# A change to a kernel

A Trainium2 kernel in raw Bass. Each change is traced through the code before it is run; then its result is given, and at the end why.

## The inputs

From the reference program:

~~~python
D_MODEL = 1024
BATCH = 1
SEQ = 1024
DEPTH = 1
DEC_BATCH = 8
DEC_SEQ = 8
PAST_LEN = 8192
PAGE_SIZE = 128
BRANCH_W = D_MODEL // 2
S5_W = BRANCH_W
S5_GROUP = 16
S5_GROUPS = S5_W // S5_GROUP
S5_STATE = 64
S5_DT_MIN = 1e-3
S5_DT_MAX = 1e-1
RWKV_W = BRANCH_W
RWKV_HEAD = 64
RWKV_HEADS = RWKV_W // RWKV_HEAD
DECAY_RANK = 64
ICLR_RANK = 64
GN_EPS = 64e-5
POOL_W = BRANCH_W
POOL_WINDOWS = (2, 4, 8, 16)
POOL_GROUPS = len(POOL_WINDOWS)
POOL_GW = POOL_W // POOL_GROUPS
POOL_BUF = max(POOL_WINDOWS) - 1
N_BRANCH = 3
RWKV_SHIFT_W = 3 * RWKV_W + DECAY_RANK + ICLR_RANK
IN_SIZES = (S5_W, S5_W, RWKV_SHIFT_W, RWKV_W, POOL_W, POOL_W, N_BRANCH * D_MODEL)
IN_W = sum(IN_SIZES)
IN_SPLITS = tuple(int(o) for o in np.cumsum(IN_SIZES)[:-1])
RWKV_SPLITS = tuple(int(o) for o in np.cumsum((RWKV_W, RWKV_W, RWKV_W, DECAY_RANK)))
NORM_EPS = 1e-6
kernel_name = "hybrid_s5_rwkv7_pool_gated_decoder_step"
~~~

The reference program's inputs, by name, type and shape:

~~~text
x_prompt: float32 [1, 1024, 1024]
x_sample: float32 [8, 8, 1024]
state_s5_re: float32 [1, 8, 32, 64]
state_s5_im: float32 [1, 8, 32, 64]
state_rwkv: float32 [1, 8, 8, 64, 64]
state_shift: float32 [1, 8, 1664]
state_pool: float32 [1, 8, 15, 512]
norm_pre: float32 [1, 1024]
norm_post: float32 [1, 1024]
w_in: float32 [1, 1024, 7296]
s5_lam_re: float32 [1, 32, 64]
s5_lam_im: float32 [1, 32, 64]
s5_log_dt: float32 [1, 32]
s5_b_re: float32 [1, 32, 64, 16]
s5_b_im: float32 [1, 32, 64, 16]
s5_c_re: float32 [1, 32, 16, 64]
s5_c_im: float32 [1, 32, 16, 64]
s5_d: float32 [1, 512]
s5_w_glu: float32 [1, 512, 512]
rwkv_mu: float32 [1, 1664]
rwkv_w0: float32 [1, 512]
rwkv_w_w2: float32 [1, 64, 512]
rwkv_a0: float32 [1, 512]
rwkv_w_a2: float32 [1, 64, 512]
rwkv_k_k: float32 [1, 512]
rwkv_k_a: float32 [1, 512]
rwkv_r_k: float32 [1, 8, 64]
rwkv_gn_w: float32 [1, 512]
rwkv_gn_b: float32 [1, 512]
pool_w: float32 [1, 4, 128, 128]
pool_scale: float32 [1, 512]
w_up_s5: float32 [1, 512, 1024]
w_up_rwkv: float32 [1, 512, 1024]
w_up_pool: float32 [1, 512, 1024]
w_o: float32 [1, 1024, 1024]
~~~

## The kernel

This version passes the check below. Parts that the changes do not touch are left out, as marked.

~~~python
from contextlib import ExitStack
import numpy as np
import concourse.bass as bass
from concourse import mybir
ALU = mybir.AluOpType
ACT = mybir.ActivationFunctionType
AX = mybir.AxisListType
F32 = mybir.dt.float32
F32R = mybir.dt.float32r
P = 128
D = 1024
KT = D // P
SEQ = 1024
NB, NS = 8, 8
NT = SEQ + NB * NS
W = 512
WB = W // P
H, HD = 8, 64
C = 64
RB = 13
# ... lines 21 to 26 left out
TILES = SEQ // P
NIN = 57
B_S5X, B_S5Z, B_RW, B_RWZ, B_PLX, B_PLZ, B_GATE = 0, 4, 8, 21, 25, 29, 33
CH = [(0, 384), (384, 384), (768, 320)]
# ... lines 31 to 47 left out
    def __init__(self, eng, sem, base=0):
        self.eng, self.sem, self.base, self.n = eng, sem, base, 0
# ... lines 50 to 56 left out
XR = 5
def phase_start(nc, io, e):
    with nc.semaphore("ident_made") as made, nc.semaphore("eps_made") as eps, nc.Block() as block:
        @block.sync
        def _(sp):
            for t in range(XR):
                sp.dma_start(e.xt[:, t, :], io["x_prompt"][0, t * P:(t + 1) * P, :]).then_inc(e.x_loaded[t], 16)
                if t == 2:
                    sp.dma_start(e.gpre_row[:, :], io["norm_pre"].to_broadcast((P, D))).then_inc(e.g_loaded, 16)
            load_w(sp, io, e, 0)
        @block.gpsimd
        def _(pool):
            pool.memset(e.ident, 0.0).then_inc(made, 1)
            pool.wait_ge(made, 1)
            pool.affine_select(out=e.ident, in_=e.ident, compare_op=ALU.not_equal, fill=1.0, base=0, pattern=[[-1, P]],
                               channel_multiplier=1).then_inc(made, 1)
            pool.wait_ge(made, 2)
        @block.vector
        def _(dve):
            dve.memset(e.eps[:, 0:1], NORM_EPS).then_inc(eps, 1)
            dve.memset(e.eps[:, 1:2], GN_EPS).then_inc(eps, 1)
# ... lines 78 to 84 stand in the diff
        self.ps = ctx.enter_context(nc.psum_tensor("setup_ps", [P, 512], F32))
        self.ps2 = self.ps[:, HD:HD + RB * NB]
        self.loaded, self.masks, self.flipped, self.made = sem("setup_loaded"), sem("setup_masks"), sem("setup_flipped"), sem("setup_made")
    def sync(self, sp):
        io, e, rows, shift, loaded = self.io, self.e, self.rows, self.shift, self.loaded
# ... lines 90 to 92 left out
        for name, (at, k) in VAT.items():
            sp.dma_start(rows[at:at + k, :], vsrc[name][0].rearrange("(b p) -> b p", p=P)).then_inc(loaded, 16)
# ... lines 95 to 100 left out
        def select(out, base, pattern, mult, fill=0.0, op=ALU.is_ge):
# ... lines 102 to 141 left out
    def tensor(self, pe):
        e, rows, shift, ps, ps2, loaded, flipped = self.e, self.rows, self.shift, self.ps, self.ps2, self.loaded, self.flipped
        n_loads = len(VECS) + 3
        pe.wait_ge(loaded, 16 * n_loads)
        pe.transpose(ps[:, 0:NVEC], rows[:, :], e.ident[0:NVEC, 0:NVEC]).then_inc(flipped, 1)
# ... lines 147 to 149 left out
    def vector(self, dve):
        e, ps, ps2, flipped, made = self.e, self.ps, self.ps2, self.flipped, self.made
        ch = Chain(dve, made)
        dve.wait_ge(flipped, 1 + RB)
        ch.after(dve.tensor_copy(e.vec[:, :], ps[:, 0:NVEC]))
        ch.after(dve.tensor_copy(e.shiftT.rearrange("p r b -> p (r b)"), ps2[:, 0:RB * NB]))
        ch.wait()
        at = VAT["k_a"][0]
        ch.after(dve.tensor_scalar(e.one_minus_ka[:, :], e.vec[:, at:at + 4], -1.0, 1.0, ALU.mult, ALU.add))
# ... lines 159 to 165 stand in the diff
        junk = sb("junk", [P, D])
        ssum, root, rstd = sb("ssum", [P, 9]), sb("root", [P, 9]), sb("rstd", [P, 9])
        ps = [ctx.enter_context(nc.psum_tensor(f"hT{i}", [P, 512], F32)) for i in range(4)]
        sq_done, root_done, rs_done, xn_done, flipped, hi_done, lo_done = [sem(n) for n in (
            "sq_done", "root_done", "rs_done", "xn_done", "h_flipped", "hi_done", "lo_done")]
        tiles = [(t * P, P if t < TILES else NB * NS) for t in range(TILES + 1)]
        setup = Setup(nc, io, e, ctx)
        with nc.Block() as block:
            @block.sync
            def _(sp):
                for t, (at, n) in list(enumerate(tiles))[XR:]:
                    sp.wait_ge(xn_done, t - XR + 1)
                    sp.wait_ge(sq_done, t - XR + 1)
                    src = io["x_prompt"][0, at:at + n, :] if t < TILES else io["x_sample"].rearrange("b t d -> (b t) d")
                    sp.dma_start(xt[0:n, t % XR, :], src).then_inc(x_loaded[t % XR], 16)
                    if t < XR + 2:
                        load_w(sp, io, e, t - XR + 1)
                setup.sync(sp)
                e.par.sync(sp)
            @block.scalar
            def _(act):
                def hi(t):
                    at, n = tiles[t]
                    act.wait_ge(flipped, t + 1)
                    for q in range(2):
                        v = ps[2 * (t % 2) + q][:, :].rearrange("p (k t) -> p k t", k=4)[:, :, 0:n]
                        act.activation(e.h_hi[:, 4 * q:4 * q + 4, at:at + n], v, ACT.Copy).then_inc(hi_done, 1)
                def split(r):
                    act.wait_ge(e.w_loaded[r], 16)
                    act.activation(e.whi[r], e.wst[r], ACT.Copy).then_inc(e.w_hi, 1)
                def take(u):
                    act.wait_ge(e.p_mm, u + 1)
                    act.activation(chunked(e.proj_out[:, u, 1:1 + NT], 0, CH[0][1]), by_time(e.proj_ps[u][:, 0:CH[0][1]]), ACT.Copy).then_inc(e.p_ev, 1)
                for t, (at, n) in enumerate(tiles):
                    act.wait_ge(x_loaded[t % XR], 16 * (t // XR + 1))
                    if t:
                        act.wait_ge(sq_done, t)
                    act.activation(junk[0:n, :], xt[0:n, t % XR, :], ACT.Square, accum_out=ssum[0:n, t:t + 1]).then_inc(sq_done, 1)
                    act.wait_ge(sq_done, t + 1)
                    act.activation(root[0:n, t:t + 1], ssum[0:n, t:t + 1], ACT.Sqrt, scale=1.0 / D, bias=e.eps[0:n, 0:1]).then_inc(root_done, 1)
                    if t == 3:
                        split(0)
                    if t >= 2:
                        hi(t - 2)
                    if t in (5, 6):
                        split(t - 4)
                take(0)
                hi(TILES - 1)
                hi(TILES)
                take(1)
                take(2)
            @block.gpsimd
            def _(pool):
                def lo(r):
                    pool.wait_ge(e.w_hi, r + 1)
                    pool.tensor_tensor(e.wlo[r], e.wst[r], e.whi[r].bitcast(F32), ALU.subtract).then_inc(e.w_lo, 1)
                    pool.wait_ge(e.w_lo, r + 1)
                setup.gpsimd(pool, lo)
                lo(2)
            @block.vector
            def _(dve):
                def lo(t):
                    at, n = tiles[t]
                    for q in range(2):
                        dve.wait_ge(hi_done, 2 * t + q + 1)
                        v = ps[2 * (t % 2) + q][:, :].rearrange("p (k t) -> p k t", k=4)[:, :, 0:n]
                        dve.tensor_tensor(e.h_lo[:, 4 * q:4 * q + 4, at:at + n], v,
                                          e.h_hi[:, 4 * q:4 * q + 4, at:at + n].bitcast(F32), ALU.subtract).then_inc(lo_done, 1)
                dve.wait_ge(g_loaded, 16)
                for t, (at, n) in enumerate(tiles):
                    dve.wait_ge(root_done, t + 1)
                    dve.reciprocal(rstd[0:n, t:t + 1], root[0:n, t:t + 1]).then_inc(rs_done, 1)
                    dve.wait_ge(rs_done, t + 1)
                    if t >= 2:
                        dve.wait_ge(flipped, t - 1)
                    dve.scalar_tensor_tensor(out=xn[0:n, t % 2, :], in0=xt[0:n, t % XR, :], scalar=rstd[0:n, t:t + 1],
                                             in1=gpre_row[0:n, :], op0=ALU.mult, op1=ALU.mult).then_inc(xn_done, 1)
                    if t >= 2:
                        lo(t - 2)
                lo(TILES - 1)
                lo(TILES)
                setup.vector(dve)
            @block.tensor
            def _(pe):
                def first_unit(piece):
                    u, part = divmod(piece, PIECES)
                    if part == 0:
                        pe.wait_ge(lo_done, 2 * 3)
                        pe.wait_ge(e.w_lo, u + 1)
                    w = CH[0][1]
                    for k in range(2 * part, 2 * part + 2):
                        mm = split_mm(pe, e.proj_ps[u][:, 0:w], e.whi[u][:, k], e.wlo[u][:, k], e.h_hi[:, k, 0:w], e.h_lo[:, k, 0:w], k == 0, k == KT - 1)
                    if part == PIECES - 1:
                        mm.then_inc(e.p_mm, 1)
                done = 0
                for t, (at, n) in enumerate(tiles):
                    pe.wait_ge(xn_done, t + 1)
                    if t >= 2:
                        pe.wait_ge(lo_done, 2 * (t - 1))
                    for k in range(KT):
                        mm = pe.transpose(ps[2 * (t % 2) + k // 4][:, (k % 4) * P:(k % 4) * P + n],
                                          xn[0:n, t % 2, k * P:(k + 1) * P], e.ident[0:n, 0:n])
                    mm.then_inc(flipped, 1)
                    for piece in range(done, UNITS_AFTER[t]):
                        first_unit(piece)
                    done = UNITS_AFTER[t]
                setup.tensor(pe)
# ... lines 273 to 285 left out
def split_mm(pe, out, whi, wlo, xhi, xlo, first, last):
    pe.matmul(out, whi, xhi, start=first, stop=False)
    pe.matmul(out, whi, xlo, start=False, stop=False)
    return pe.matmul(out, wlo, xhi, start=False, stop=last)
# ... lines 290 to 293 left out
        at = 0
# ... lines 295 to 309 left out
class MakeParams:
    LOADS = 17
    def __init__(self, nc, io, ctx, room_a, room_b, room_c):
        sem = lambda n: ctx.enter_context(nc.semaphore(n))
        sb = lambda n, s, d=F32: ctx.enter_context(nc.sbuf_tensor(n, s, d))
        self.io = io
        self.tile = sb("par_tile", [P, S5Params.SIZE])
        self.v = S5Params(self.tile)
        at = 2 * G * GC
# ... lines 319 to 330 left out
        io = self.io
# ... lines 332 to 367 left out
        tt, ts = dve.tensor_tensor, dve.tensor_scalar
# ... lines 369 to 465 left out
def phase_project(nc, io, e):
# ... lines 467 to 469 left out
    with ExitStack() as ctx:
        sem = lambda n: nc.alloc_semaphore(name=n)
        sb = lambda n, s, d=F32: ctx.enter_context(nc.sbuf_tensor(n, s, d))
        wst, whi, wlo, w_loaded, hi_done, lo_done = e.wst, e.whi, e.wlo, e.w_loaded, e.w_hi, e.w_lo
        out, ps = e.proj_out, e.proj_ps
        Q = [ctx.enter_context(nc.psum_tensor(f"s5_ps{i}", [P, 512], F32)) for i in range(5)]
        stored = [sem(f"p_stored{i}") for i in range(R)]
        mm_done, ev_done, zero = e.p_mm, e.p_ev, sem("p_zero")
# ... lines 478 to 482 left out
        par.ps, par.c_ps = Q[0:2], Q[2:4]
# ... lines 484 to 509 left out
        with nc.Block() as block:
# ... lines 511 to 557 left out
            def _(pool):
# ... lines 559 to 610 left out
            def _(dve):
# ... lines 612 to 692 left out
            def _(pe):
# ... lines 694 to 782 left out
            def _(act):
# ... lines 784 to 844 left out
N_UNITS = N_FILL * 3
GLU0 = N_UNITS
UP0 = N_UNITS + 3 * WB
def pieces(i, stage_name):
    at = HEAD["end"] + i * BEFORE["end"]
# ... lines 850 to 852 left out
UP_WEIGHTS = ("w_up_s5", "w_up_rwkv", "w_up_pool")
UPS = [(br, m, c) for br in range(3) for m in range(KT) for c in range(3)]
# ... lines 855 to 860 stand in the diff
    def __init__(self, e, i, prompt):
        self.i, self.prompt = i, prompt
        self.T = P if prompt else NB * NS
        self.halves = (0, 1) if prompt else (0,)
        self.turned = slice(0, P) if prompt else slice(C, P)
# ... lines 866 to 869 left out
        self.step = C if prompt else NS
    def fv(self, t):
        return t[:, 0:4 * self.T].rearrange("p (b t) -> p b t", b=4)
def phase_rwkv(nc, io, e):
    with ExitStack() as ctx:
        sem = lambda n: nc.alloc_semaphore(name=n)
        sb = lambda n, s, d=F32: ctx.enter_context(nc.sbuf_tensor(n, s, d))
        wst, whi, wlo, stage = e.fw, e.fw_hi, e.fw_lo, sb("f_out", [P, 3, CH[0][1]])
        fps = [ctx.enter_context(nc.psum_tensor(f"f_ps{i}", [P, 512], F32)) for i in range(2)]
        fw_loaded = [sem(f"fw_loaded{i}") for i in range(2)]
        f_stored = [sem(f"f_stored{i}") for i in range(3)]
        fw_hi, fw_lo, f_mm, f_free = sem("fw_hi"), sem("fw_lo"), sem("f_mm"), sem("f_bank_free")
        tiles = ExitStack()
        sb = lambda n, s, d=F32: tiles.enter_context(nc.sbuf_tensor(n, s, d))
# ... lines 884 to 888 left out
        sg, av, cs, pr, pi, kk0, sq, nr, kk, kf, bonus, y_tile = (fm(n) for n in (
# ... lines 890 to 903 left out
        s0t = pm_all[:, RB * P:RB * P + NB * 4 * HD].rearrange("p (x b k) -> p x b k", x=NB, k=HD)
# ... lines 905 to 908 left out
        zo = kk.rearrange("p (z q s) -> p z q s", z=2, s=NS)
        s_new = s0_rows.rearrange("p x b k -> p (x b k)").rearrange("p (b x k) -> p b x k", b=4, x=NB)
        tiles.close()
        sb = lambda n, s, d=F32: ctx.enter_context(nc.sbuf_tensor(n, s, d))
        EX, ES_ = BUF + SEQ, BUF + NS
        act_y, u5, acc = e.early[:, WB:KT], e.early[:, KT + WB:2 * KT], e.early[:, KT:2 * KT]
# ... lines 915 to 921 stand in the diff
        sb("gap0", [P, 80])
        ux, usx = sb("pool_ext", [P, 2, EX]), sb("pool_ext_s", [P, WB, NB, ES_])
        tail_s = sb("pool_tail_s", [P, WB, NB * BUF])
        sb("gap1", [P, 416])
        uy, uz = sb("branch_y", [P, 2, NT]), sb("branch_z", [P, 2, NT])
        with nc.sbuf_tensor("prompt_rows", [P, 2 * W], F32) as rows2:
            rows_p, st_rows = rows2[0:BUF, 0:W], rows2[0:HD, W:2 * W].rearrange("v (h k) -> v h k", k=HD)
        sums, ssums = sb("pool_sum", [P, 2, EX]), sb("pool_ssum", [P, 2, NB, ES_])
        pooled = sb("pooled", [P, NT])
        shift_rows, rows_s = sb("shift_rows_new", [1 + NB, RB * P]), sb("pool_rows_s", [NB * BUF, W])
        yh, yl = e.m_hi[:, 0:WB], e.m_hi[:, WB:KT]
        hi_of = (e.h_hi[:, 0:WB], yh, e.h_hi[:, 0:WB])
        lo_of = (e.h_hi[:, WB:KT], yl, e.h_hi[:, WB:KT])
        (y5_loaded, w5_loaded, z5_loaded, gelu, u_made, out5, hi5, lo5, r_prod, r_hi, r_lo, gated, summed, m_hi, m_lo,
# ... lines 936 to 941 stand in the diff
        scr = lambda b0, k, a, b: e.scratch[b0:b0 + k, :, a:b].rearrange("b p t -> p b t")
        def w_count(g):
            return 16 * (g // 2) if g < N_FILL else 16 * (N_FILL // 2 - 1) + 32 * ((g - N_FILL) // 2 + 1)
        Q = [ctx.enter_context(nc.psum_tensor(f"q{i}", [P, 512], F32)) for i in range(6)]
        ev = {n: sem("r_" + n) for n in (
            "raw_loaded", "pm", "shift", "tanh", "lora_mm", "gates", "sq", "ssq_mm", "floor", "root", "cs", "decay", "kf", "feat",
            "bonus", "turned", "turned_sb", "prod_mm", "t_init", "tm_mm", "tm_sb", "prod_sb", "abm", "abm0", "x_mm", "x_sb",
            "tx_mm", "tmn", "xt_mm", "ttn", "y_mm", "y_sb", "z0_mm", "w_sb", "tw_mm", "nz_sb", "s1_mm", "s_sb", "o0_mm",
            "o0_sb", "o_mm", "cen", "gsq", "gvar", "groot", "on", "on_mm", "y_out", "y_stored",
            "s0_loaded", "s0_mm", "s0_sb", "ar_sb", "zo_mm", "zo_sb", "zo2_mm", "s0d", "vzm", "up_mm", "s_new", "so_mm", "so_sb", "so_out")}
        v = e.vec
        def vb(name, T, blocks=None):
            at, k = VAT[name]
            return v[:, at:at + k].rearrange("p (b o) -> p b o", o=1).to_broadcast((P, k, T))
# ... lines 956 to 959 left out
        def half(x, par):
            return x.rearrange("p (b o) t -> p b o t", o=2)[:, :, par]
# ... lines 962 to 967 stand in the diff
        def bank_free(n):
            before = [k for k in range(n) if up_bank(k) == up_bank(n)]
            return before[-1] + 1 if before else 0
        with nc.Block() as block:
            @block.sync
            def _(sp):
                def load_w(g):
                    if g >= 2:
                        sp.wait_ge(fw_lo, g - 1)
                    if g >= N_FILL:
                        br, m0 = divmod(2 * (g - N_FILL), KT)
                        for j in range(2):
                            sp.dma_start(wst[:, g % 2, WB * j:WB * j + WB], io[UP_WEIGHTS[br]][0].rearrange("(k p) (m n) -> m p k n", p=P, n=P)[m0 + j]).then_inc(fw_loaded[g % 2], 16)
                        return
                    b = FILL_BLOCKS[g]
                    sp.dma_start(wst[:, g % 2], io["w_in"][0, :, b * P:(b + 1) * P].rearrange("(k p) m -> p k m", p=P)).then_inc(fw_loaded[g % 2], 16)
# ... lines 984 to 998 left out
                    sp.dma_start(e.y_scr[1, :, :, i * P:i * P + n], y_tile[:, 0:4 * n].rearrange("p (b t) -> p b t", b=4)).then_inc(ev["y_stored"], 16)
# ... lines 1000 to 1019 left out
                for g in range(n):
# ... lines 1021 to 1026 left out
                    if g == n - 1:
# ... lines 1028 to 1032 left out
                        sp.dma_start(u5, scr(B_S5Z, WB, 1, 1 + NT)).then_inc(z5_loaded, 16)
# ... lines 1034 to 1041 left out
                for q in range(3, N_UP):
# ... lines 1043 to 1045 left out
                    if q == 12:
                        sp.wait_ge(taken, 7)
                        sp.dma_start(e.outs["p_shift"][0], shift_rows[0:1, :]).then_inc(stored, 16)
                        sp.dma_start(e.outs["s_shift"][0], shift_rows[1:1 + NB, :]).then_inc(stored, 16)
# ... lines 1050 to 1055 stand in the diff
            @block.gpsimd
            def _(pool):
                def lo(g):
                    pool.wait_ge(fw_hi, g + 1)
                    pool.tensor_tensor(wlo[:, g % 2], wst[:, g % 2], whi[:, g % 2].bitcast(F32), ALU.subtract).then_inc(fw_lo, 1)
# ... lines 1061 to 1106 left out
            def _(act):
# ... lines 1108 to 1125 left out
                def gates(t):
# ... lines 1127 to 1132 left out
                    for b in range(4):
                        for q, (dst, name) in enumerate(((sg, "w0"), (av, "a0"))):
                            at = VAT[name][0] + b
                            act.activation(fv(dst)[:, b], Q[(0, 3)[q]][:, b * T:(b + 1) * T], ACT.Sigmoid,
                                           bias=v[:, at:at + 1]).then_inc(ev["gates"], 1)
# ... lines 1138 to 1149 left out
                def body(t):
# ... lines 1151 to 1171 left out
                    for q, bank in enumerate((4, 5, 0)):
                        act.wait_ge(ev["turned"], i * 3 + (q + 1))
                        if t.prompt:
                            d, rows = (vt, bCt, kCt)[q], slice(0, P)
                        else:
                            d, rows = (vz, kCs, kCs)[q], (slice(0, T), slice(T, P), slice(0, T))[q]
# ... lines 1178 to 1193 left out
                    for c in t.halves:
                        evacuate(f"W{c}")
                        rows = slice(C * c, C * c + C) if t.prompt else slice(T, P)
# ... lines 1197 to 1257 left out
                def load_pool_gate(g):
                    if g >= 2:
                        act.wait_ge(p_lo, g - 1)
                    else:
                        act.wait_ge(r_lo, g + 3)
                    act.dma_start(uz[:, g % 2], e.scratch[B_PLZ + g, :, 1:1 + NT]).then_inc(yz_loaded[g % 2], 16)
                def branch_high(b):
                    act.wait_ge(r_prod, b + 1)
                    act.activation(yh[:, b], uy[:, b % 2], ACT.Copy).then_inc(r_hi, 1)
                def up_high(g):
                    act.wait_ge(f_mm, UP0 + PAIR * (g - N_FILL - 1))
                    hi(g)
                def pool_high(g):
                    act.wait_ge(f_mm, UP0 + 3 * KT)
                    act.wait_ge(p_out, 3 * (g + 1))
                    act.activation(hi_of[2][:, g], uy[:, g % 2], ACT.Copy).then_inc(p_hi, 1)
# ... lines 1274 to 1279 stand in the diff
                    elif q < 5:
                        r = (q - 1) * 4
                        n = min(4, RB - r) * P
                        act.activation(shift_rows[:, r * P:r * P + n], Q[(4, 5, 3, 4)[q - 1]][0:1 + NB, 0:n], ACT.Copy).then_inc(taken, 1)
                    elif q == 5:
                        act.activation(rows_p, Q[5][0:BUF, :], ACT.Copy).then_inc(taken, 1)
                    else:
                        act.activation(rows_s[:, :], Q[3][0:NB * BUF, :], ACT.Copy).then_inc(taken, 1)
# ... lines 1288 to 1310 left out
                for b in range(3 * KT):
# ... lines 1312 to 1325 left out
                        if g < 2:
                            load_pool_gate(g + 2)
# ... lines 1328 to 1335 stand in the diff
                ch = Chain(dve, ch_sem)
                tt = dve.tensor_tensor
                def shift(t, part):
                    i, T = t.i, t.T
                    pm, cur = pms[i % 2][:, :, 0:T], raw[:, :, 1:P + 1] if t.prompt else raw[:, :, 0:T]
                    if part == 0:
                        dve.wait_ge(ev["raw_loaded"], i * 16 + 16)
                        if t.prompt:
                            tt(pm, raw[:, :, 0:P], cur, ALU.subtract).then_inc(ev["shift"], 2)
                        else:
                            c4 = cur.rearrange("p r (b s) -> p r b s", s=NS)
                            d4 = pm.rearrange("p r (b s) -> p r b s", s=NS)
                            tt(d4[:, :, :, 1:NS], c4[:, :, :, 0:NS - 1], c4[:, :, :, 1:NS], ALU.subtract).then_inc(ev["shift"], 1)
                            tt(d4[:, :, :, 0], e.shiftT, c4[:, :, :, 0], ALU.subtract).then_inc(ev["shift"], 1)
                    elif part < 3:
                        rs = (slice(0, 7), slice(7, RB))[part - 1]
# ... lines 1352 to 1401 left out
                def body(t):
# ... lines 1403 to 1416 left out
                    rows, rs = slice(0, T), t.turned
# ... lines 1418 to 1597 left out
                def up(n):
                    br, m, c = UPS[n]
                    at, w = CH[c]
                    dve.wait_ge(f_mm, UP0 + n + 1)
                    dve.wait_ge(g_loaded[c], 16 * (n // 3 + 1))
                    a, p = acc[:, m, at:at + w], up_banks[up_bank(n)][:, 0:w]
                    if br == 0:
                        tt(a, p, stage[:, c, 0:w], ALU.mult).then_inc(gated, 1)
                    else:
                        tt(gu[:, n % 2, 0:w], p, stage[:, c, 0:w], ALU.mult).then_inc(gated, 1)
                        dve.wait_ge(gated, n + 1)
                        tt(a, a, gu[:, n % 2, 0:w], ALU.add).then_inc(summed, 1)
                        dve.wait_ge(summed, n + 1 - 3 * KT)
                def pool_zero():
                    pch.after(dve.memset(ux[:, :, 0:BUF], 0.0))
                    for g, w in enumerate(WIN):
                        pch.after(dve.memset(inv[:, g, :], 1.0 / w))
                    pch.wait()
                    for pos in range(BUF):
# ... lines 1617 to 1622 stand in the diff
                keys(first)
                decay_sums(first)
# ... lines 1625 to 1630 left out
                for b in range(3 * KT):
                    for c in range(3):
                        up(3 * b + c)
                    if b == 0:
# ... lines 1635 to 1637 left out
                        dve.tensor_copy(tail9[:, :, :], tail[:, :, 0:1 + NB * NS:NS]).then_inc(tails, 1)
# ... lines 1639 to 1671 left out
                    if b == 11:
                        pool_scale(2)
# ... lines 1674 to 1679 stand in the diff
                one = dict(start=True, stop=True)
                def sample_state():
# ... lines 1682 to 1686 left out
                    rows = s0_rows.rearrange("p x b k -> p (x b) k")
                    for r, bank in enumerate((0, 3, 4, 5)):
# ... lines 1689 to 1736 left out
                def up(n):
# ... lines 1738 to 1742 left out
                    if n < 3:
                        pe.wait_ge(f_free, UP0 + 2)
                        pe.wait_ge(lo5, c + 1)
                    if bank_free(n):
                        pe.wait_ge(gated, bank_free(n))
# ... lines 1748 to 1752 left out
                    if n == 6 * KT:
                        pe.wait_ge(p_lo, WB)
                    for k in range(WB):
                        kk_ = WB * (m % 2) + k
# ... lines 1757 to 1762 stand in the diff
                    return mm
                def turn_old():
# ... lines 1765 to 1798 left out
                def body(t):
# ... lines 1800 to 1843 left out
                    for n in range(t.levels):
# ... lines 1845 to 1869 left out
                        for q in range(2):
# ... lines 1871 to 1873 left out
                            for h in range(4 * q, 4 * q + 4):
# ... lines 1875 to 1877 left out
                                for c in t.halves:
                                    xt = quad(XTB[q], 1 - c, 1 - c, (h % 4) * C, xm, tt_, h, **one)
# ... lines 1880 to 1888 left out
                    def to_state(c, l, r, fresh):
                        for b in range(4):
                            for par in (0, 1):
                                h, rows = 2 * b + par, slice(C * c, C * c + C)
# ... lines 1893 to 2020 left out
                for b in range(3 * KT):
# ... lines 2022 to 2026 left out
                    if b in (2, 3):
# ... lines 2028 to 2127 stand in the diff
    dram = lambda n, s: nc.dram_tensor(n, s, F32).ap()
    e.scratch = dram("projected", (NIN, P, NT + 1))
    e.y_scr = dram("y_branches", (3, P, WB, NT))
    e.u5_scr = dram("s5_u_chunks", (P, WB, L5, J5))
    e.y5_scr = dram("s5_y_chunks", (P, WB, L5, J5))
    with ExitStack() as ctx:
        sb = lambda n, s, d=F32: ctx.enter_context(nc.sbuf_tensor(n, s, d))
        e.ident = sb("ident", [P, P])[:, :]
        e.vec = sb("vec", [P, NVEC])
        e.eps = sb("eps", [P, 2])
# ... lines 2138 to 2143 stand in the diff
            e.up_strict = sb("up_strict", [P, C])[:, :]
            e.up_incl = sb("up_incl", [P, C])[:, :]
# ... lines 2146 to 2149 left out
            e.keep_s = sb("keep_s", [P, WB * NB * NS])[:, :]
            e.seq_of = sb("seq_of", [P, NB])[:, :]
            e.one_minus_ka = sb("one_minus_ka", [P, 4])
            e.shiftT = sb("shiftT", [P, RB, NB])[:, :, :]
            e.lora_w = sb("lora_w", [P, W])
            with nc.sbuf_tensor("early", [P, 2 * KT, NT], F32) as e.early:
                pass
            e.h_hi = sb("h_hi", [P, KT, NT], F32R)
            e.h_lo = sb("h_lo", [P, KT, NT], F32R)
            fctx = ExitStack()
            e.fw, e.fw_hi, e.fw_lo = (fctx.enter_context(nc.sbuf_tensor(n, [P, 2, KT, P], d)) for n, d in (
                ("fw", F32), ("fw_hi", F32R), ("fw_lo", F32R)))
            with ExitStack() as pctx:
                sbp = lambda n, s, d=F32: pctx.enter_context(nc.sbuf_tensor(n, s, d))
                semp = lambda n: pctx.enter_context(nc.semaphore(n))
                e.wst, e.whi, e.wlo = ([x[:, 0], x[:, 1], sbp(n, [P, KT, P], d)[:, :, :]] for x, n, d in (
                    (e.fw, "w3", F32), (e.fw_hi, "w3_hi", F32R), (e.fw_lo, "w3_lo", F32R)))
                e.proj_out = sbp("proj_out", [P, RW, NT + 1])
                e.s5_rooms = [sbp(n, [P, k]) for n, k in (("s5_es", 2 * GB * P), ("s5_rot", 2 * GB * JP), ("s5_scan", GB * JP))]
                e.par = MakeParams(nc, io, pctx, *e.s5_rooms)
# ... lines 2170 to 2190 stand in the diff
    "state_s5_re",
    "state_s5_im",
# ... lines 2193 to 2196 left out
    "norm_post",
# ... lines 2198 to 2238 left out
def kernel(**inputs):
# ... lines 2240 to 2244 left out
    arrays, io, outs = {}, {}, {}
    for name in _INS:
        a = _np.ascontiguousarray(inputs[name])
        arrays[f"in_{name}_dram"] = a
        io[name] = nc.dram_tensor(f"in_{name}_dram", a.shape, _mybir.dt.from_np(a.dtype), kind="ExternalInput").ap()
    for name, shape in _OUTS:
        outs[name] = nc.dram_tensor(f"out_{name}_dram", shape, _mybir.dt.float32, kind="ExternalOutput").ap()
# ... lines 2252 to 2254 left out
~~~

## The check

Each version is built for the chip and then run in the instruction-level simulator with its race detector on. The run must end, and the outputs must be finite and agree with the reference within bounds. A version can fail by a data race, a semaphore race, a deadlock, NaN or inf, wrong values, a read of memory that it has not written, or a refusal by the build. The simulator fills memory that was never written with NaN and refuses most reads of bytes that still belong to an earlier tile.

## Change 1, to the kernel above

~~~diff
--- before.py
+++ after.py
@@ -78,7 +78,7 @@
             dve.wait_ge(eps, 2)
 class Setup:
     def __init__(self, nc, io, e, ctx):
-        sem = lambda n: ctx.enter_context(nc.semaphore(n))
+        sem = lambda n: nc.alloc_semaphore(name=n)
         self.io, self.e = io, e
         self.rows = ctx.enter_context(nc.sbuf_tensor("vec_rows", [NVEC, P], F32))
         self.shift = ctx.enter_context(nc.sbuf_tensor("shift_rows", [NB, RB * P], F32))
@@ -159,7 +159,7 @@
         ch.wait()
 def phase_norm(nc, io, e):
     with ExitStack() as ctx:
-        sem = lambda n: ctx.enter_context(nc.semaphore(n))
+        sem = lambda n: nc.alloc_semaphore(name=n)
         sb = lambda n, s, d=F32: ctx.enter_context(nc.sbuf_tensor(n, s, d))
         xt, gpre_row, x_loaded, g_loaded = e.xt, e.gpre_row, e.x_loaded, e.g_loaded
         xn = sb("xn", [P, 2, D])
@@ -855,6 +855,8 @@
 N_UP = len(UPS)
 PAIR = 6
 POOL_AT = (8, 10, 13, 15)
+XY = 4
+OUT_AT = 2 * KT
 PROD = [((1, 2), 0), ((3, 5), 0), ((3, 5), 1), ((4, 0), 0)]
 XB, TXB, XTB = (1, 2), (3, 5), (4, 0)
 class Tile:
@@ -915,7 +917,15 @@
         y5 = e.early[:, 0:WB].rearrange("p b (t j) -> p b t j", t=L5)
         w5 = e.early[:, KT:KT + 2].rearrange("p b t -> p (b t)")[:, 0:WB * W].rearrange("p (k m) -> p k m", m=W)
         gate5 = e.early[:, KT + 2:KT + 4].rearrange("p b t -> p (b t)")[:, 0:4 * CH[0][1]].rearrange("p (q t) -> p q t", q=4)
-        gu, tail = sb("up_gu", [P, 2, CH[0][1]]), sb("rw_tail", [P, RB, 1 + NB * NS])
+        with nc.sbuf_tensor("wo_hi", [P, KT, D], F32R) as wo_hi, nc.sbuf_tensor("wo_lo", [P, KT, D], F32R) as wo_lo, \
+                nc.sbuf_tensor("out_junk", [P, D // 2], F32) as junk:
+            pass
+        wo_raw = e.m_raw[:, KT - 2:KT, 0:D]
+        x_res, y_new, gpost, gu = e.early[:, 0:XY, 0:D], e.early[:, XY:2 * XY, 0:D], e.gpost, e.gu
+        o_ss = e.o_sums[:, 0:2 * (TILES + 1)].rearrange("p (h t) -> p h t", h=2)
+        o_s1, o_root, o_rstd = (e.o_sums[:, q * (TILES + 1):(q + 1) * (TILES + 1)] for q in (2, 3, 4))
+        sb("gap2", [P, 2 * CH[0][1]])
+        tail = sb("rw_tail", [P, RB, 1 + NB * NS])
         tail9, old = sb("shift_cols", [P, RB, 1 + NB]), sb("pool_old", [NB * BUF, W])
         fresh, tail_p = sb("pool_fresh", [P, WB, NB * NS]), sb("pool_tail", [P, WB, BUF])
         pw, inv = sb("pool_weights", [P, WB, P]), sb("pool_inv", [P, WB, BUF])
@@ -936,6 +946,11 @@
          t_loaded, flip_old, flip, tails, taken, stored, p_ready, p_chain, p_mm, p_out, p_hi, p_lo) = [sem("e_" + n) for n in (
              "y5_loaded", "w5_loaded", "z5_loaded", "gelu", "u_made", "out5", "hi5", "lo5", "r_prod", "r_hi", "r_lo", "gated", "summed",
              "m_hi", "m_lo", "t_loaded", "flip_old", "flip", "tails", "taken", "stored", "p_ready", "p_chain", "p_mm", "p_out", "p_hi", "p_lo")]
+        (wo_split, wo_made, gp_loaded, o_mm, o_sq, o_s1_done, o_root_done, o_rs, o_normed, o_summed) = [sem("o_" + n) for n in (
+            "w_hi", "w_lo", "g_loaded", "mm", "sq", "s1_done", "root_done", "rs", "normed", "summed")]
+        wo_loaded = [sem(f"o_w_loaded{i}") for i in range(2)]
+        xr_loaded, yo_stored = [sem(f"o_x_loaded{i}") for i in range(XY)], [sem(f"o_y_stored{i}") for i in range(XY)]
+        out_tiles = [(t * P, P if t < TILES else NB * NS) for t in range(TILES + 1)]
         yz_loaded = [sem(f"e_yz_loaded{i}") for i in range(2)]
         g_loaded = [sem(f"e_g_loaded{i}") for i in range(3)]
         ux_loaded = [sem(f"e_ux_loaded{i}") for i in range(2)]
@@ -962,6 +977,7 @@
         def level_at(t, n, q):
             return (t.i * 5 + n) * 2 + (q + 1)
         up_banks = [fps[0], fps[1], Q[0], Q[1]]
+        out_banks = [(Q[2], Q[3]), (Q[4], Q[5]), (fps[0], fps[1]), (Q[0], Q[1])]
         FIRST4 = 4
         def up_bank(n):
             return n % 2 if n < FIRST4 else n % 4
@@ -1050,6 +1066,22 @@
                         sp.dma_start(e.outs["p_pool"][0, 0], rows_p).then_inc(stored, 16)
                         sp.dma_start(e.outs["s_pool"][0].rearrange("b t w -> (b t) w"), rows_s[:, :]).then_inc(stored, 16)
                         sp.dma_start(e.outs["p_rwkv"][0, 0].rearrange("h v k -> v h k"), st_rows).then_inc(stored, 16)
+                def rows(name, t, n):
+                    a = io[name] if name[0] == "x" else e.outs[name]
+                    return a[0, t * P:t * P + n, :] if t < TILES else a.rearrange("b t d -> (b t) d")
+                def load_x(t):
+                    n = out_tiles[t][1]
+                    sp.dma_start(x_res[0:n, t % XY], rows("x_prompt" if t < TILES else "x_sample", t, n)).then_inc(xr_loaded[t % XY], 16)
+                sp.wait_ge(f_mm, UP0 + N_UP)
+                for t in range(XY):
+                    load_x(t)
+                for t, (at, n) in enumerate(out_tiles):
+                    sp.wait_ge(o_summed, t + 1)
+                    sp.dma_start(rows("y_prompt" if t < TILES else "y_sample", t, n), y_new[0:n, t % XY]).then_inc(yo_stored[t % XY], 16)
+                    if t + XY < len(out_tiles):
+                        load_x(t + XY)
+                for r in range(XY):
+                    sp.wait_ge(yo_stored[r], 16 * len(range(r, len(out_tiles), XY)))
                 sp.wait_ge(stored, 16 * 5)
                 sp.wait_ge(ev["y_stored"], 16 * (TILES + 1))
                 sp.wait_ge(ev["so_out"], 16 * 16)
@@ -1274,6 +1306,22 @@
                 def merged_high(m):
                     act.wait_ge(summed, 3 * (KT + m + 1))
                     act.activation(e.m_hi[:, m], acc[:, m], ACT.Copy).then_inc(m_hi, 1)
+                def load_wo(k):
+                    if k >= 2:
+                        act.wait_ge(wo_made, k - 1)
+                    act.dma_start(wo_raw[:, k % 2], io["w_o"][0, k * P:(k + 1) * P, :]).then_inc(wo_loaded[k % 2], 16)
+                def wo_high(k):
+                    act.wait_ge(wo_loaded[k % 2], 16 * (k // 2 + 1))
+                    act.activation(wo_hi[:, k], wo_raw[:, k % 2], ACT.Copy).then_inc(wo_split, 1)
+                def out_norm(t):
+                    at, n = out_tiles[t]
+                    for h in range(2):
+                        act.wait_ge(o_mm, 2 * t + h + 1)
+                        if t or h:
+                            act.wait_ge(o_sq, 2 * t + h)
+                        act.activation(junk[0:n, :], out_banks[t % 4][h][0:n, :], ACT.Square, accum_out=o_ss[0:n, h, t:t + 1]).then_inc(o_sq, 1)
+                    act.wait_ge(o_s1_done, t + 1)
+                    act.activation(o_root[0:n, t:t + 1], o_s1[0:n, t:t + 1], ACT.Sqrt, scale=1.0 / D, bias=e.eps[0:n, 0:1]).then_inc(o_root_done, 1)
                 def take(q):
                     if q == 0:
                         act.activation(st_rows, Q[3][0:HD, :].rearrange("v (h k) -> v h k", k=HD), ACT.Copy).then_inc(taken, 1)
@@ -1328,8 +1376,27 @@
                     if b in (6, 9):
                         load_pool(b // 3)
                     if b > 2 * KT:
+                        if b == 3 * KT - 1:
+                            act.wait_ge(wo_made, KT)
                         merged_high(b - 2 * KT - 1)
+                    if b == OUT_AT:
+                        act.wait_ge(gated, 3 * OUT_AT)
+                        act.wait_ge(p_lo, WB)
+                        act.wait_ge(stored, 16 * 5)
+                        load_wo(0)
+                        load_wo(1)
+                        act.dma_start(gpost[:, :], io["norm_post"].to_broadcast((P, D))).then_inc(gp_loaded, 16)
+                        wo_high(0)
+                    if OUT_AT < b < 3 * KT - 2:
+                        wo_high(b - OUT_AT)
+                        load_wo(b - OUT_AT + 1)
+                    if b == 3 * KT - 2:
+                        load_wo(KT - 1)
+                        wo_high(KT - 2)
+                        wo_high(KT - 1)
                 merged_high(KT - 1)
+                for t in range(TILES + 1):
+                    out_norm(t)
             @block.vector
             def _(dve):
                 ch_sem = sem("r_vec_chain")
@@ -1617,6 +1684,25 @@
                         g0 = [g for g, w in enumerate(WIN) if w > pos + 1][0]
                         pch.after(dve.memset(inv[:, g0:WB, pos:pos + 1], 1.0 / (pos + 1)))
                     pch.wait()
+                def wo_low(k):
+                    dve.wait_ge(wo_split, k + 1)
+                    tt(wo_lo[:, k], wo_raw[:, k % 2], wo_hi[:, k].bitcast(F32), ALU.subtract).then_inc(wo_made, 1)
+                def out_rows(t):
+                    at, n = out_tiles[t]
+                    dve.wait_ge(o_sq, 2 * t + 2)
+                    tt(o_s1[0:n, t:t + 1], o_ss[0:n, 0, t:t + 1], o_ss[0:n, 1, t:t + 1], ALU.add).then_inc(o_s1_done, 1)
+                    dve.wait_ge(o_root_done, t + 1)
+                    dve.reciprocal(o_rstd[0:n, t:t + 1], o_root[0:n, t:t + 1]).then_inc(o_rs, 1)
+                    dve.wait_ge(o_rs, t + 1)
+                    if t >= XY:
+                        dve.wait_ge(yo_stored[t % XY], 16 * (t // XY))
+                    for h in range(2):
+                        d = slice(512 * h, 512 * h + 512)
+                        dve.scalar_tensor_tensor(out=y_new[0:n, t % XY, d], in0=out_banks[t % 4][h][0:n, :], scalar=o_rstd[0:n, t:t + 1],
+                                                 in1=gpost[0:n, d], op0=ALU.mult, op1=ALU.mult).then_inc(o_normed, 1)
+                    dve.wait_ge(xr_loaded[t % XY], 16 * (t // XY + 1))
+                    dve.wait_ge(o_normed, 2 * t + 2)
+                    tt(y_new[0:n, t % XY], y_new[0:n, t % XY], x_res[0:n, t % XY], ALU.add).then_inc(o_summed, 1)
                 first = Tile(e, 0, True)
                 for part in range(4):
                     shift(first, part)
@@ -1674,6 +1760,14 @@
                         pool_block(3)
                     if b == 13:
                         pool_scale(3)
+                    if OUT_AT <= b < 3 * KT - 1:
+                        wo_low(b - OUT_AT)
+                    if b == 3 * KT - 2:
+                        wo_low(KT - 1)
+                dve.wait_ge(gp_loaded, 16)
+                dve.wait_ge(f_mm, UP0 + N_UP)
+                for t in range(TILES + 1):
+                    out_rows(t)
             @block.tensor
             def _(pe):
                 mm_ = pe.matmul
@@ -1757,6 +1851,35 @@
                         mm = split_mm(pe, up_banks[up_bank(n)][:, 0:w], whi[:, g % 2, kk_], wlo[:, g % 2, kk_], hi_of[br][:, k, at:at + w],
                                       lo_of[br][:, k, at:at + w], k == 0, k == WB - 1)
                     mm.then_inc(f_mm, 1)
+                def out_mm(t, h, k):
+                    at, n = out_tiles[t]
+                    d = slice(512 * h, 512 * h + 512)
+                    mm = split_mm(pe, out_banks[t % 4][h][0:n, :], e.m_hi[:, k, at:at + n], e.h_lo[:, k, at:at + n],
+                                  wo_hi[:, k, d], wo_lo[:, k, d], k == 0, k == KT - 1)
+                    if k == KT - 1:
+                        mm.then_inc(o_mm, 1)
+                def out_first():
+                    pe.wait_ge(p_out, 3 * WB)
+                    for t in range(2):
+                        for k in range(KT - 1):
+                            if t == 0:
+                                pe.wait_ge(wo_made, k + 1)
+                                pe.wait_ge(m_lo, k + 1)
+                            for h in range(2):
+                                out_mm(t, h, k)
+                    pe.wait_ge(wo_made, KT)
+                    pe.wait_ge(m_lo, KT)
+                    for t in range(2):
+                        for h in range(2):
+                            out_mm(t, h, KT - 1)
+                def out_tile(t):
+                    if t == 2:
+                        pe.wait_ge(gated, N_UP)
+                    if t >= 4:
+                        pe.wait_ge(o_normed, 2 * (t - 3))
+                    for h in range(2):
+                        for k in range(KT):
+                            out_mm(t, h, k)
                 def shift_cols(r0, bank):
                     for r in range(r0, min(r0 + 4, RB)):
                         mm = pe.transpose(Q[bank][0:1 + NB, (r - r0) * P:(r - r0 + 1) * P], tail9[:, r, :], e.ident)
@@ -2028,100 +2151,9 @@
                         turn_tails(b - 1)
                     if b in (5, 7, 9, 12):
                         pool_products((5, 7, 9, 12).index(b))
-def phase_out(nc, io, e):
-    with ExitStack() as ctx:
-        sem = lambda n: ctx.enter_context(nc.semaphore(n))
-        sb = lambda n, s, d=F32: ctx.enter_context(nc.sbuf_tensor(n, s, d))
-        wst = sb("wo", [P, 2, D])
-        whi, wlo = sb("wo_hi", [P, KT, D], F32R), sb("wo_lo", [P, KT, D], F32R)
-        gpost = sb("gpost_row", [P, D])
-        xt, yt = sb("x_res", [P, 2, D]), sb("y_out_tile", [P, 2, D])
-        junk = sb("out_junk", [P, 512])
-        ss, s1, root, rstd = sb("o_ss", [P, 2, 9]), sb("o_s1", [P, 9]), sb("o_root", [P, 9]), sb("o_rstd", [P, 9])
-        ps = [ctx.enter_context(nc.psum_tensor(f"out_ps{i}", [P, 512], F32)) for i in range(8)]
-        w_loaded = [sem(f"wo_loaded{i}") for i in range(2)]
-        x_loaded = [sem(f"xr_loaded{i}") for i in range(2)]
-        y_stored = [sem(f"yo_stored{i}") for i in range(2)]
-        g_loaded, w_hi, w_lo, mm_done, sq, s1_done, root_done, rs, normed, summed = [sem("o_" + n) for n in (
-            "g_loaded", "w_hi", "w_lo", "mm", "sq", "s1_done", "root_done", "rs", "normed", "summed")]
-        tiles = [(t * P, P if t < TILES else NB * NS) for t in range(TILES + 1)]
-        with nc.Block() as block:
-            @block.sync
-            def _(sp):
-                def rows(name, t, n):
-                    a = io[name] if name[0] == "x" else e.outs[name]
-                    return a[0, t * P:t * P + n, :] if t < TILES else a.rearrange("b t d -> (b t) d")
-                def load_x(t):
-                    n = tiles[t][1]
-                    sp.dma_start(xt[0:n, t % 2], rows("x_prompt" if t < TILES else "x_sample", t, n)).then_inc(x_loaded[t % 2], 16)
-                for k in range(KT):
-                    if k >= 2:
-                        sp.wait_ge(w_lo, k - 1)
-                    sp.dma_start(wst[:, k % 2], io["w_o"][0, k * P:(k + 1) * P, :]).then_inc(w_loaded[k % 2], 16)
-                sp.dma_start(gpost[:, :], io["norm_post"].to_broadcast((P, D))).then_inc(g_loaded, 16)
-                load_x(0)
-                load_x(1)
-                for t, (at, n) in enumerate(tiles):
-                    sp.wait_ge(summed, t + 1)
-                    sp.dma_start(rows("y_prompt" if t < TILES else "y_sample", t, n), yt[0:n, t % 2]).then_inc(y_stored[t % 2], 16)
-                    if t + 2 < len(tiles):
-                        load_x(t + 2)
-                sp.wait_ge(y_stored[0], 16 * 5)
-                sp.wait_ge(y_stored[1], 16 * 4)
-            @block.gpsimd
-            def _(pool):
-                for k in range(KT):
-                    pool.wait_ge(w_hi, k + 1)
-                    pool.tensor_tensor(wlo[:, k], wst[:, k % 2], whi[:, k].bitcast(F32), ALU.subtract).then_inc(w_lo, 1)
-            @block.tensor
-            def _(pe):
-                def products(t, k):
-                    at, n = tiles[t]
-                    for h in range(2):
-                        d = slice(512 * h, 512 * h + 512)
-                        mm = split_mm(pe, ps[2 * (t % 4) + h][0:n, :], e.m_hi[:, k, at:at + n], e.h_lo[:, k, at:at + n],
-                                      whi[:, k, d], wlo[:, k, d], k == 0, k == KT - 1)
-                    if k == KT - 1:
-                        mm.then_inc(mm_done, 1)
-                for k in range(KT):
-                    pe.wait_ge(w_lo, k + 1)
-                    for t in range(4):
-                        products(t, k)
-                for t in range(4, len(tiles)):
-                    pe.wait_ge(normed, 2 * (t - 3))
-                    for k in range(KT):
-                        products(t, k)
-            @block.scalar
-            def _(act):
-                for k in range(KT):
-                    act.wait_ge(w_loaded[k % 2], 16 * (k // 2 + 1))
-                    act.activation(whi[:, k], wst[:, k % 2], ACT.Copy).then_inc(w_hi, 1)
-                for t, (at, n) in enumerate(tiles):
-                    act.wait_ge(mm_done, t + 1)
-                    for h in range(2):
-                        if t or h:
-                            act.wait_ge(sq, 2 * t + h)
-                        act.activation(junk[0:n, :], ps[2 * (t % 4) + h][0:n, :], ACT.Square, accum_out=ss[0:n, h, t:t + 1]).then_inc(sq, 1)
-                    act.wait_ge(s1_done, t + 1)
-                    act.activation(root[0:n, t:t + 1], s1[0:n, t:t + 1], ACT.Sqrt, scale=1.0 / D, bias=e.eps[0:n, 0:1]).then_inc(root_done, 1)
-            @block.vector
-            def _(dve):
-                dve.wait_ge(g_loaded, 16)
-                for t, (at, n) in enumerate(tiles):
-                    dve.wait_ge(sq, 2 * t + 2)
-                    dve.tensor_tensor(s1[0:n, t:t + 1], ss[0:n, 0, t:t + 1], ss[0:n, 1, t:t + 1], ALU.add).then_inc(s1_done, 1)
-                    dve.wait_ge(root_done, t + 1)
-                    dve.reciprocal(rstd[0:n, t:t + 1], root[0:n, t:t + 1]).then_inc(rs, 1)
-                    dve.wait_ge(rs, t + 1)
-                    if t >= 2:
-                        dve.wait_ge(y_stored[t % 2], 16 * (t // 2))
-                    for h in range(2):
-                        d = slice(512 * h, 512 * h + 512)
-                        dve.scalar_tensor_tensor(out=yt[0:n, t % 2, d], in0=ps[2 * (t % 4) + h][0:n, :], scalar=rstd[0:n, t:t + 1],
-                                                 in1=gpost[0:n, d], op0=ALU.mult, op1=ALU.mult).then_inc(normed, 1)
-                    dve.wait_ge(x_loaded[t % 2], 16 * (t // 2 + 1))
-                    dve.wait_ge(normed, 2 * t + 2)
-                    dve.tensor_tensor(yt[0:n, t % 2], yt[0:n, t % 2], xt[0:n, t % 2], ALU.add).then_inc(summed, 1)
+                out_first()
+                for t in range(2, TILES + 1):
+                    out_tile(t)
 def build(nc, io, outs):
     e = Env()
     e.outs = outs
@@ -2138,6 +2170,9 @@
         e.s_a = sb("s_a", [P, 4, HD])
         with ExitStack() as rctx:
             sb = lambda n, s, d=F32: rctx.enter_context(nc.sbuf_tensor(n, s, d))
+            with nc.sbuf_tensor("gpost_row", [P, D], F32) as e.gpost, nc.sbuf_tensor("up_gu", [P, 2, CH[0][1]], F32) as e.gu, \
+                    nc.sbuf_tensor("o_sums", [P, 5 * (TILES + 1)], F32) as e.o_sums:
+                pass
             e.ones_bd = sb("ones_bd", [P, P])[:, :]
             e.lv = sb("level_masks", [P, 5, C])[:, :, :]
             e.eye2 = sb("eye_halves", [P, C])[:, :]
@@ -2170,21 +2205,21 @@
                 e.proj_ps = [pctx.enter_context(nc.psum_tensor(f"proj_ps{i}", [P, 512], F32)) for i in range(RW)]
                 e.p_mm, e.p_ev = semp("p_mm"), semp("p_ev")
                 e.w_loaded, e.w_hi, e.w_lo = [semp(f"pw_loaded{i}") for i in range(RW)], semp("pw_hi"), semp("pw_lo")
-                with ExitStack() as nctx:
-                    e.xt, e.gpre_row = (nctx.enter_context(nc.sbuf_tensor(n, s, F32, side="right")) for n, s in (
-                        ("xt", [P, XR, D]), ("gpre_row", [P, D])))
-                    e.x_loaded, e.g_loaded = [semp(f"x_loaded{i}") for i in range(XR)], semp("g_loaded")
-                    phase_start(nc, io, e)
-                    phase_norm(nc, io, e)
                 with nc.cleanup_on_exit():
+                    with ExitStack() as nctx:
+                        e.xt, e.gpre_row = (nctx.enter_context(nc.sbuf_tensor(n, s, F32, side="right")) for n, s in (
+                            ("xt", [P, XR, D]), ("gpre_row", [P, D])))
+                        e.x_loaded, e.g_loaded = [semp(f"x_loaded{i}") for i in range(XR)], semp("g_loaded")
+                        phase_start(nc, io, e)
+                        phase_norm(nc, io, e)
                     phase_project(nc, io, e)
             with nc.sbuf_tensor("merged_hi", [P, KT, NT], F32R, side="right") as e.m_hi:
+                pass
+            with nc.sbuf_tensor("merged_raw", [P, KT, NT], F32, side="right") as e.m_raw:
                 pass
             with nc.cleanup_on_exit():
                 phase_rwkv(nc, io, e)
             fctx.close()
-            with nc.sbuf_tensor("merged_hi_kept", [P, KT, NT], F32R, side="right"):
-                phase_out(nc, io, e)
 _INS = (
     "x_prompt",
     "x_sample",
~~~

### Trace

1. Hunks in order.
   - `Setup` and `phase_norm`: semaphores come from `nc.alloc_semaphore`.
   - Constants `XY = 4`, `OUT_AT = 16`.
   - Buffers: `wo_hi`, `wo_lo`, `junk` are opened and closed before `gap2`, so they share bytes with the pool-phase buffers. `wo_raw` is blocks 6, 7 of `e.m_raw`. `x_res`, `y_new` lie in `e.early[:, 0:8]`. `gu`, `gpost`, `o_sums` come from `build`.
   - New semaphores; `out_banks` over all eight banks.
   - SP: x loads, y stores. ACT: `load_wo`, `wo_high`, `out_norm`. DVE: `wo_low`, `out_rows`. PE: `out_first`, `out_tile`. `phase_out` is removed.
   - `build`: three overlaid tensors, wider `cleanup_on_exit`, `m_raw`.

2. Semaphore lifetime. The norm semaphores now live until the cleanup that encloses `phase_start`, `phase_norm` and `phase_project`. Values start at zero and names (`sq_done`, `setup_loaded`) differ from the project ones printed. Ten names meet ten targets in the `o_` list, and "o_mm" differs from "r_o_mm". What `nc.Block` does at its end is not printed, and the Trainium skill does not say; no fault can be rested there. About 64 `ev` semaphores, 34 `e_` ones and 20 new ones stay under the 256 on the core, of which some are reserved.

3. Space of the overlay. `wo_hi` and `wo_lo` are 32768 B each and `junk` is 2048: 67584 B. The buffers from `gap2` on are 3072+3380+468+2048+1024+240+2048+240 = 12520, then 320+8312+2944+1920+1664 = 27680, then 8704+8704+8312+1472+4352+6656+2048 = 67928 B. The overlay ends at least 344 B inside, and `gap2` is exactly the old `gu` size, so nothing else moves.

4. Are the overlaid bytes dead when `wo_high(0)` writes? ACT at b=16 waits `gated` 48, `p_lo` 4, `stored` 80. `p_lo` follows `p_hi`, which follows `p_out` 12: `uy`, `uz`, `pw`, `pooled`, `inv` are consumed. `stored` 80 is all five DMAs at `q == 12`, which follow `taken` 7, covering `shift_rows`, `rows_s`, `rows_p`, `st_rows` and the transposes of `old` and the tails. DVE's own pool steps end at b=13. `wo_lo` is written after `wo_split`, hence after the same waits. The RWKV tiles below (`s_out`, read by the DMAs counted in `so_out`) are awaited visibly only at SP's end; their addresses and earlier waits are left out, so this stays undecided.

5. `wo_raw` against `m_hi`. `merged_hi` and `merged_raw` are opened from the right in turn with equal size, so they are the same bytes. Blocks 6, 7 held `yl`, read by units n=24..47; `gated` 48 means DVE consumed unit 47, so PE has finished. ACT writes blocks 0..5 at b=17..22. Block 6 is written at b=23 after `act.wait_ge(wo_made, KT)`, block 7 after the loop. No early overwrite.

6. Weight pipeline by hand.
   - b=16: ACT loads 0, 1 and splits 0; DVE `wo_low(0)`, made 1.
   - b=17: ACT `wo_high(1)`, then `load_wo(2)` needs made 1. Middle, b=20: `wo_high(4)`, `load_wo(5)` needs made 4, from DVE at b=19.
   - b=22: `load_wo(7)` needs made 6, from DVE b=21; `wo_high(6)`, `wo_high(7)`; DVE does `wo_low(6)`, `wo_low(7)`, made 8.
   - b=23 needs made 8.
   Slot `k % 2` is reloaded only after `wo_low(k-2)`, and each `wo_loaded` has one DMA in flight: the count of 16 per load is exact, as the DMA page of the Trainium skill requires.

7. Can that loop lock? ACT at b waits on DVE's b−1. DVE's units there need weights split by `up_high`, whose call sites are left out; `up_high(g)` itself needs only the groups up to g−2. `merged_high(b-17)` already waits for DVE's `summed` of b−1, so the added waits ask for the same trip plus `wo_low`, and that needs a `wo_high` issued one ACT trip earlier. At b=22 DVE waits on ACT's `wo_high(6)` and `wo_high(7)`, after waits that end with DVE b=21. No cycle shows.

8. PSUM. `out_first` writes Q[2..5]: `p_out` 12 frees the pool products, and `wo_made` 1 descends from `stored` 80, hence from `taken` 7, so the ACT reads of Q[3..5] are over. Tile 2 (fps) waits `gated` 72, covering tile 3's Q[0], Q[1]. Tile 4 waits `o_normed` 2, tile 8 waits 10: tile 0 and tile 4 normalised, and their squares came before through `o_sq`. Four groups are open at once, each in its own bank, so `start` clears only its own bits, by the zero-region rule of the Trainium skill. ACT reading one half while PE writes the other touches different banks. `o_mm` rises t0h0, t0h1, t1h0, t1h1, matching `2 * t + h + 1`.

9. Operands. `out_mm` for block k waits `m_lo` k+1 and `wo_made` k+1; block 7 waits 8 and 8. Weights are written as F32R by ACT and DVE. `scalar_tensor_tensor` takes one PSUM tensor; the rest is in SBUF. Legal.

10. `x_res` and `y_new`. `early` (69632 B) was released before `h_hi` and `h_lo` of 34816 B each, so blocks 0..7 are `h_hi`, which feeds the third branch. SP and DVE both wait `f_mm` at `UP0 + N_UP`, so those matmuls have finished. `acc` is `h_lo`, untouched. Loads: `xr_loaded[0]` is awaited at 16, 32, 48 for t=0, 4, 8; `load_x(t+4)` follows `o_summed` t+1. Stores: t=4 waits `yo_stored[0]` 16, t=8 waits 32. SP's final counts are 48, 32, 32, 32.

11. Do `gpost`, `gu`, `o_sums` (4096+3072+180 = 7348 B) stay short of `h_hi`? The printed tensors there sum to 2560+1024+32+16+416+2048 = 6096 B, and lines 2146 to 2149 hold more, unseen. The needed 1252 B cannot be checked. In time, `gu` is first written at n=24, after PE's RWKV-branch product, when `lora_w` and `shiftT` are past use; `gpost` comes at b=16. The unseen tail of the sample state work is the only possible late reader.

12. Statistics chain. `o_ss` → wait `o_sq` 2t+2 → `o_s1_done` → ACT `Sqrt` → `o_root_done` → reciprocal → wait `o_rs` → two writes → wait `o_normed` 2t+2 → add. Every same-engine read of a fresh result has its wait; `junk` rewrites are held by `o_sq`. The removed block's `normed`, `summed`, `sq` waits all reappear, and `gp_loaded` replaces `g_loaded`.

13. Forecast: every printed reuse is closed. The riskiest access is `wo_hi` over the pool buffers, closed by the waits on `gated`, `p_lo` and `stored` at `b == OUT_AT`. The remaining doubt is a race or clobber through the unseen `s_out` store or the unseen mask sizes. A pass is expected.

Verdict before the run: it passes the check (chance of passing: 73 in 100).

### Result

The version passed the check. It also gave the right result on a Trainium2 chip.

## Why change 1 passed

A near version deadlocked:

~~~text
DeadlockException: Deadlock detected!
simulate(): machine quiescent with 44 timeline(s) still parked — deadlock:
  core 0 I-16566: parked on SemWait { wait: SyncWait { sync_type: semaphore, id: 139, ant_name: Some("e_m_lo"), wait_mode: sem_ge_imm, wait_value: Some(7), wait_reg: None }, receive_overhead_ns: 29 }
  core 0 I-16583: 
~~~

From that version to this one:

~~~diff
--- before.py
+++ after.py
@@ -1388,10 +1388,11 @@
                         act.dma_start(gpost[:, :], io["norm_post"].to_broadcast((P, D))).then_inc(gp_loaded, 16)
                         wo_high(0)
-                    if OUT_AT < b < 3 * KT - 1:
+                    if OUT_AT < b < 3 * KT - 2:
                         wo_high(b - OUT_AT)
-                        if b < 3 * KT - 2:
-                            load_wo(b - OUT_AT + 1)
-                        else:
-                            wo_high(KT - 1)
+                        load_wo(b - OUT_AT + 1)
+                    if b == 3 * KT - 2:
+                        load_wo(KT - 1)
+                        wo_high(KT - 2)
+                        wo_high(KT - 1)
                 merged_high(KT - 1)
                 for t in range(TILES + 1):
@@ -2206,11 +2207,11 @@
                 e.w_loaded, e.w_hi, e.w_lo = [semp(f"pw_loaded{i}") for i in range(RW)], semp("pw_hi"), semp("pw_lo")
                 with nc.cleanup_on_exit():
-                  with ExitStack() as nctx:
-                    e.xt, e.gpre_row = (nctx.enter_context(nc.sbuf_tensor(n, s, F32, side="right")) for n, s in (
-                        ("xt", [P, XR, D]), ("gpre_row", [P, D])))
-                    e.x_loaded, e.g_loaded = [semp(f"x_loaded{i}") for i in range(XR)], semp("g_loaded")
-                    phase_start(nc, io, e)
-                    phase_norm(nc, io, e)
-                  phase_project(nc, io, e)
+                    with ExitStack() as nctx:
+                        e.xt, e.gpre_row = (nctx.enter_context(nc.sbuf_tensor(n, s, F32, side="right")) for n, s in (
+                            ("xt", [P, XR, D]), ("gpre_row", [P, D])))
+                        e.x_loaded, e.g_loaded = [semp(f"x_loaded{i}") for i in range(XR)], semp("g_loaded")
+                        phase_start(nc, io, e)
+                        phase_norm(nc, io, e)
+                    phase_project(nc, io, e)
             with nc.sbuf_tensor("merged_hi", [P, KT, NT], F32R, side="right") as e.m_hi:
                 pass
~~~

The easiest place to break was the last trip of the `w_o` pipeline on ACT. `load_wo` must run for k = 0..7, and every `wo_high(k)` needs its own load. Here b = 16 loads 0 and 1, b = 17..21 load 2..6, and b = 22 runs `load_wo(KT - 1)` before `wo_high(KT - 1)`. Slot 1 thus gets loads 1, 3, 5 and 7, which meets the wait `16 * (k // 2 + 1)` = 64. `load_wo(7)` itself waits `wo_made` 6, given by DVE's `wo_low(5)` at b = 21, so nothing loops.

The near version loaded only when `b < 3 * KT - 2`; at b = 22 its `else` ran `wo_high(KT - 1)` without a load. Slot 1 stayed at 48 against 64 and ACT stopped there. `merged_high(5)` had already run in that trip, but `merged_high(6)` at b = 23 did not, so `m_lo` could reach only 6. In `out_first`, k = 6 passes `wo_made` 7 and then parks on `m_lo` 7, the printed `e_m_lo` wait with value 7. ACT's own parked wait is not in the printed part of the message, so that link is likely, though the count is certain. The rule comes from the code: a wait needs as many increments as it counts.

The trace in hindsight. The forecast was right. Step 6 decided it: it runs b = 22 with `load_wo(7)` and `wo_made` 6 and counts 16 per load, exactly the place where the near version failed. Step 7 then rules out a cycle. Steps 2, 4, 7 and 11 leaned on left-out lines: the end of a block, the RWKV tiles under `wo_hi`, the call sites of `up_high`, and the mask sizes needed for 1252 more bytes. The simulator pass settles that no race or clobber was met in them under the checker; the separate chip run gave the right result, which says no more than that for its own run.

To carry over. When a double-buffered load loop is folded into another loop's trips, list each load and each consumer index through the last trip, and check that every slot's final wait count equals 16 times the loads issued to it.
